# A change to a kernel

A Trainium2 kernel in raw Bass. Each change is traced through the code before it is run; then its result is given, and at the end why.

## The inputs

From the reference program:

~~~python
D_MODEL = 1024
BATCH = 1
SEQ = 256
DEPTH = 2
A_QK_DIM = 64
A_V_DIM = 2 * A_QK_DIM
A_WIDTH = D_MODEL // 2
A_HEADS = A_WIDTH // A_V_DIM
Q_BLOCK = 128
ROPE_THETA = 10000.0
POOL_WINDOWS = (2, 4, 8, 16)
B_WIDTH = D_MODEL // 2
POOL_GROUP = B_WIDTH // len(POOL_WINDOWS)
AB_IN = 3 * A_WIDTH + B_WIDTH
C_DIM = 128
C_HEADS = D_MODEL // C_DIM
C_IN = 4 * D_MODEL
CHUNK = 64
D_FF = ((8 * D_MODEL // 3 + 255) // 256) * 256
ALPHA = (2 * DEPTH) ** 0.25
BETA = (8 * DEPTH) ** -0.25
LN_EPS = 1e-5
N_AB = (DEPTH + 1) // 2
N_C = DEPTH // 2
kernel_name = "diffattn_pool_hgrn2_macaron_deepnorm"
_drawn_inputs = setup_inputs
def setup_inputs(seed: int = 0) -> dict:
    key = jax.random.key(seed)
    ks = jax.random.split(key, 20)
    def n(k, shape, s):
        return jax.random.normal(k, shape, jnp.float32) * s
    x = n(ks[0], (BATCH, SEQ, D_MODEL), 1.0)
    offsets = jax.random.randint(ks[1], (BATCH, 1), 0, 4096, dtype=jnp.int32)
    positions = offsets + jnp.arange(SEQ, dtype=jnp.int32)[None, :]
    return {
        "x": x,
        "positions": positions,
        "ln_gain": 1.0 + n(ks[2], (DEPTH, 3, D_MODEL), 0.05),
        "ln_bias": n(ks[3], (DEPTH, 3, D_MODEL), 0.02),
        "ffn1_w_in": n(ks[4], (DEPTH, D_MODEL, 2 * D_FF), D_MODEL ** -0.5),
        "ffn1_w_out": n(ks[5], (DEPTH, D_FF, D_MODEL), BETA * D_FF ** -0.5),
        "ffn2_w_in": n(ks[6], (DEPTH, D_MODEL, 2 * D_FF), D_MODEL ** -0.5),
        "ffn2_w_out": n(ks[7], (DEPTH, D_FF, D_MODEL), BETA * D_FF ** -0.5),
        "ab_w_in": n(ks[8], (N_AB, D_MODEL, AB_IN), D_MODEL ** -0.5),
        "ab_w_o": n(ks[9], (N_AB, A_WIDTH + B_WIDTH, D_MODEL), BETA * (A_WIDTH + B_WIDTH) ** -0.5),
        "diff_lambda": n(ks[10], (N_AB, 4, A_QK_DIM), 0.1),
        "diff_subln": 1.0 + n(ks[11], (N_AB, A_V_DIM), 0.05),
        "pool_w": n(ks[12], (N_AB, len(POOL_WINDOWS), POOL_GROUP, POOL_GROUP), POOL_GROUP ** -0.5),
        "pool_scale": 1.0 + n(ks[13], (N_AB, B_WIDTH), 0.1),
        "c_w_in": n(ks[14], (N_C, D_MODEL, C_IN), D_MODEL ** -0.5),
        "c_w_o": n(ks[15], (N_C, D_MODEL, D_MODEL), BETA * D_MODEL ** -0.5),
        "c_norm": 1.0 + n(ks[16], (N_C, C_DIM), 0.05),
        "hgrn_gamma": n(ks[17], (DEPTH, D_MODEL), 0.1),
    }
def setup_inputs(seed=0):
    import zlib
    import numpy as np
    out = dict(_drawn_inputs(seed))
    spreads = {}
    factors = {'diff_subln': 5.021, 'pool_scale': 2.676, 'c_norm': 5.266, 'hgrn_gamma': 8.0}
    for name, (base, spread) in spreads.items():
        noise = np.random.default_rng([zlib.crc32(name.encode()), seed]).standard_normal(out[name].shape)
        drawn = base * np.exp(spread * noise) if base else spread * noise
        out[name] = __import__('jax').numpy.asarray(drawn.astype(out[name].dtype))
    for name, factor in factors.items():
        out[name] = (out[name] * factor).astype(out[name].dtype)
    return out
~~~

## The kernel

This version passes the check below. Parts that the changes do not touch are left out, as marked.

~~~python
from contextlib import ExitStack
import concourse.bass as bass
from concourse import mybir
ALU = mybir.AluOpType
ACT = mybir.ActivationFunctionType
AX = mybir.AxisListType
F32 = mybir.dt.float32
F32R = mybir.dt.float32r
I32 = mybir.dt.int32
U8 = mybir.dt.uint8
P = 128
D = 1024
SEQ = 256
TT = SEQ // P
KB = D // P
# ... lines 16 to 22 left out
UNIT = 2048
RAW = 3
RING = 6
# ... lines 26 to 28 left out
DEPTH = 2
ALPHA = (2 * DEPTH) ** 0.25
LN_EPS = 1e-5
LAMBDA_INIT = 0.2
# ... lines 33 to 43 left out
ORDER = ("F0", "AB", "F1", "F2", "C", "F3")
def build(nc, x, positions, ln_gain, ln_bias, ffn1_w_in, ffn1_w_out, ffn2_w_in, ffn2_w_out, ab_w_in, ab_w_o,
          diff_lambda, diff_subln, pool_w, pool_scale, c_w_in, c_w_o, c_norm, hgrn_gamma, consts, out):
    with ExitStack() as ctx:
        def sb(name, shape, dt=F32):
            return ctx.enter_context(nc.sbuf_tensor(name, shape, dt))
        def sem(name):
            return ctx.enter_context(nc.semaphore(name))
        raw = sb("raw", [P, RAW, UNIT])
        w_hi = sb("w_hi", [P, RING, UNIT], F32R)
        w_lo = sb("w_lo", [P, RING, UNIT], F32R)
        x_tok = sb("x_tok", [P, TT, D])
        xT_hi = sb("xT_hi", [P, KB, SEQ], F32R)
        xT_lo = sb("xT_lo", [P, KB, SEQ], F32R)
        hT_hi = sb("hT_hi", [P, 2, 512], F32R)
        hT_lo = sb("hT_lo", [P, 2, 512], F32R)
        ffn_tok = sb("ffn_tok", [P, 2, TT, FC])
        ln_gb = sb("ln_gb", [P, 2, D])
        arena = sb("arena", [P, 8704])
        decay = sb("decay", [P, N_DECAY, P], F32R)
        level_mask = sb("level_mask", [P, NL, P], U8)
        ident = sb("ident", [P, P])
        causal = sb("causal", [P, P])
        stats = sb("stats", [P, TT, 2, 6])
        mv = sb("mv", [P, TT, 2])
        veps = sb("veps", [P, TT])
        rstd = sb("rstd", [P, TT])
        mhalf = sb("mhalf", [P, 8])
        cols = sb("cols", [P, 8])
        lam = sb("lam", [P, 8])
        sm_max = sb("sm_max", [P, TT, 2, 2])
        sm_sum = sb("sm_sum", [P, TT, 2, HEADS_A])
        sm_fac = sb("sm_fac", [P, TT, 4])
        eps_sum = sb("eps_sum", [P, TT, HEADS_A])
        pos_f = sb("pos_f", [P, TT])
        ssq = sb("ssq", [P, 2, 8])
        kq_own = sb("kq_own", [P, 2, TT, 2])
        pos_i = sb("pos_i", [P, TT], I32)
        psum = ctx.enter_context(nc.psum_tensor("psum", [P, 8, 512], F32))
        bank = [psum[:, i] for i in (0, 1, 4, 5, 2, 3, 6, 7)]
        pair = [psum[:, 2 * i:2 * i + 2] for i in (0, 2, 1, 3)]
        Y = [bank[0:2], bank[2:4]]
        G = bank[4:6]
# ... lines 87 to 94 left out
        y_done, var_ready, rstd_ready, x_ready = sem("y_done"), sem("var_ready"), sem("rstd_ready"), sem("x_ready")
        xT_done, xT_hi_ready, xT_lo_ready = sem("xT_done"), sem("xT_hi_ready"), sem("xT_lo_ready")
        dve_step, act_step, pool_step = sem("dve_step"), sem("act_step"), sem("pool_step")
        out_stored = sem("out_stored")
        S = {n: sem(n) for n in (
            "ab_tables_landed", "pool_tables_landed", "angles_ready", "sincos_ready", "lambda_products", "lambda_exps",
            "rope_done", "u_ready", "v_ready", "qkT_done", "qkT_ready",
            "scores_done", "maxima_ready", "probs_ready", "weights_ready", "weightsT_done", "weightsT_ready", "o_done",
            "eps_ready", "o_squares", "o_rms", "o_ready", "oT_done", "oT_hi", "oT_lo",
            "dT_done", "dT_ready", "poolT_done", "poolT_hi", "poolT_lo",
# ... lines 105 to 110 left out
        AB_CHUNKS = (0, 1, 2, 3)
# ... lines 112 to 116 left out
        for name, n in (("F0", FFN_UNITS), ("AB", 2 * len(AB_CHUNKS) + 4), ("F1", FFN_UNITS), ("F2", FFN_UNITS),
                        ("C", 2 * len(C_CHUNKS) + 4), ("F3", FFN_UNITS)):
            if name in ORDER:
# ... lines 120 to 125 left out
        NORMS = {"F0": (0, 0.5 / ALPHA), "AB": (1, 1.0 / ALPHA), "F1": (2, 0.5 / ALPHA),
                 "F2": (3, 0.5 / ALPHA), "C": (4, 1.0 / ALPHA), "F3": (5, 0.5 / ALPHA)}
        SILUS = {"F0": 0, "F1": 1, "F2": 2, "F3": 3}
        BEFORE_C = "F2" if "C" in ORDER else None
        BEFORE_AB = "F0" if "AB" in ORDER else None
        CHUNKS_BEFORE, n = {}, 0
        for name in ORDER:
# ... lines 133 to 136 left out
        for m, name in enumerate(ORDER):
            if name in FFN:
                kinds = "AB" + "ABO" * (NC - 1) + "Y"
            else:
                kinds = "AB" * len(AB_CHUNKS if name == "AB" else C_CHUNKS) + "OOOY"
            for kind in kinds:
# ... lines 143 to 148 left out
                else:
                    used_by.append((y_done, 4 * (m + 1), 0))
        block = ctx.enter_context(nc.Block())
        def region(a, *shape):
            n = 1
            for s in shape:
                n *= s
            v = arena[:, a:a + n]
            if len(shape) == 2:
                v = v.rearrange("p (a b) -> p a b", a=shape[0])
# ... lines 159 to 164 stand in the diff
        v_tok = region(1024, TT, 512)
        qk_rot = region(2048, 2, TT, 512)
        u_tok = region(2048, TT, 512)
        qT = region(4096, HEADS_A, SEQ)
        dT = region(5120, 4, SEQ)
# ... lines 170 to 179 left out
        wts = [ln_gb[:, 0, 0:256].rearrange("p (h k) -> p h k", h=2),
               ln_gb[:, 0, 512:1024].rearrange("p (h k) -> p h k", h=2)]
        wT = [ln_gb[:, 1, 0:256].rearrange("p (h b f) -> p h b f", h=2, b=1),
              ln_gb[:, 1, 512:1024].rearrange("p (h b f) -> p h b f", h=2, b=2)]
# ... lines 184 to 199 left out
        gam = region(1536, 2, D)
        lb_tmp = region(7168, D)
# ... lines 202 to 205 left out
        def _(sp):
            def load_gate_up(n, n_static, w, kh, c):
                load_halves(n, n_static, w, kh, 2, 0, c)
            def load_halves(n, n_static, w, kh, parts, g0, c):
                if not (type(n) is int and n < RAW):
                    sp.wait_ge(lo_ready, n - RAW + 1)
                dst = raw[:, n_static % RAW].rearrange("p (k g f) -> p k g f", k=4, g=2)
                src = w.rearrange("(k p) (g f) -> p k g f", p=P, g=parts)
                for g in range(2):
                    sp.dma_start(dst[:, :, g], src[:, 4 * kh:4 * kh + 4, g0 + g, bass.ds(c * FC, FC)]
                                 ).then_inc(raw_landed[n_static % RAW], 16)
            def load_rows(n, n_static, w, c):
                sp.wait_ge(lo_ready, n - RAW + 1)
                for k in range(2):
                    sp.dma_start(raw[:, n_static % RAW, k * D:(k + 1) * D], w[bass.ds((2 * c + k) * P, P), :]
                                 ).then_inc(raw_landed[n_static % RAW], 16)
            for name in ORDER:
                s0 = phases[name]
                if name in FFN:
# ... lines 225 to 228 left out
                    if s0 == 0:
                        sp.dma_start(x_tok[:, 1], x[0, P:2 * P]).then_inc(x_landed[1], 16)
# ... lines 231 to 233 left out
                    with sp.Fori(0, NPAIR) as i:
                        for par in range(2):
                            a = s0 + 5 + 3 * par
                            for kh in range(2):
                                load_gate_up(i * 6 + (a + kh), a + kh, wi, kh, i * 2 + (2 + par))
                            load_rows(i * 6 + (a + 2), a + 2, wo, i * 2 + (1 + par))
# ... lines 240 to 244 left out
                else:
                    w_in, w_out, order = ((ab_w_in[0], ab_w_o[0], AB_CHUNKS) if name == "AB"
                                          else (c_w_in[0], c_w_o[0], C_CHUNKS))
                    for j, c in enumerate(order):
                        for kh in range(2):
# ... lines 250 to 253 left out
                            sp.wait_ge(lo_ready, n - RAW + 1)
                            for k in range(0, 4, 2):
                                sp.dma_start(
                                    raw[:, n % RAW, k * 512:(k + 2) * 512].rearrange("p (k f) -> p k f", k=2),
                                    w_in.rearrange("(k p) f -> p k f", p=P)[:, 4 * kh + k:4 * kh + k + 2,
                                                                            c * 512:(c + 1) * 512]
                                ).then_inc(raw_landed[n % RAW], 16)
# ... lines 261 to 272 stand in the diff
            def step(ins):
                steps[0] += 1
                ins.then_inc(act_step, 1)
                act.wait_ge(act_step, steps[0])
            def split_hi(n, i=None):
                slot, use = n % RAW, n // RAW
                if n >= N_UNITS:
                    return
                if i is None:
                    act.wait_ge(raw_landed[slot], 32 * (use + 1))
# ... lines 283 to 285 left out
                else:
                    used, value, per_iteration = used_by[n - RING]
                    act.wait_ge(raw_landed[slot], i * (32 * RING // RAW) + 32 * (use + 1))
                    act.wait_ge(used, i * per_iteration + value)
                nc.scalar.copy(w_hi[:, n % RING], raw[:, slot]).then_inc(hi_ready, 1)
# ... lines 291 to 298 left out
            def ffn_hidT(name, c, par):
                act.wait_ge(hidT_done, c + (SILUS[name] * NH + 1))
                nc.scalar.copy(hT_hi[:, par], T[0]).then_inc(hidT_hi, 1)
            def ffn(name, m):
# ... lines 303 to 328 left out
                with act.Fori(0, NPAIR) as i:
                    for par in range(2):
                        n, c = s0 + 8 + 3 * par, i * 2 + (2 + par)
# ... lines 332 to 335 left out
                        ffn_hidT(name, c, par)
# ... lines 337 to 425 left out
            def mix_c(m):
# ... lines 427 to 429 left out
                for g in range(GROUPS):
                    par = g % 2
                    for slot, (j, t) in enumerate(SLOTS[g]):
# ... lines 433 to 446 left out
                        else:
# ... lines 448 to 451 left out
                            nc.scalar.copy(val[:, par, t], src[:, 0:256]).then_inc(S["val_ready"], 1)
# ... lines 453 to 486 left out
            def log_decay(g):
                par = g % 2
# ... lines 489 to 492 left out
                nc.scalar.copy(hT_hi[:, par].rearrange("p (t f) -> p t f", t=TT), logf).then_inc(S["logf_hi"], 1)
# ... lines 494 to 522 left out
            act.dma_start(x_tok[:, 0], x[0, 0:P]).then_inc(x_landed[0], 16)
# ... lines 524 to 527 left out
            for m, name in enumerate(ORDER):
# ... lines 529 to 535 left out
        def _(dve):
            steps = [0]
            def step(ins):
                steps[0] += 1
                ins.then_inc(dve_step, 1)
                dve.wait_ge(dve_step, steps[0])
            def split_lo(n, i=None):
# ... lines 543 to 545 left out
                nc.vector.tensor_tensor(w_lo[:, n % RING], raw[:, n % RAW], w_hi[:, n % RING].bitcast(F32),
                                        ALU.subtract).then_inc(lo_ready, 1)
            def xT_split(m, t):
                for h in range(2):
                    dve.wait_ge(xT_hi_ready, 4 * m + 2 * t + h + 1)
                    dst = (slice(None), slice(4 * h, 4 * h + 4), slice(t * P, (t + 1) * P))
                    nc.vector.tensor_tensor(xT_lo[dst], T[h].rearrange("p (k f) -> p k f", k=4),
                                            xT_hi[dst].bitcast(F32), ALU.subtract).then_inc(xT_lo_ready, 1)
            def norm_stats(name, t):
                n, factor = NORMS[name]
                y = Y if name in FFN else Y_MIX[name]
                for h in range(2):
                    dve.wait_ge(y_done, 4 * n + 2 * t + h + 1)
                    xs = x_tok[:, t, h * 512:(h + 1) * 512]
# ... lines 560 to 566 stand in the diff
                dve.wait_ge(gb_landed, 32 * (n + 1))
                for h in range(2):
                    xs = x_tok[:, t, h * 512:(h + 1) * 512]
                    ins = nc.vector.scalar_tensor_tensor(out=xs, in0=xs, scalar=mv[:, t, 0:1],
# ... lines 571 to 584 stand in the diff
                norm_scale(name, t)
            def ffn_hidden(name, t, g, nth, hid):
                dve.wait_ge(silu_ready, nth + (2 * SILUS[name] * NC + 1))
                nc.vector.tensor_tensor(hid, g[:, FC:2 * FC], ffn_tok[:, 0, t], ALU.mult).then_inc(hid_ready, 1)
            def ffn_hidT(name, c, par):
                dve.wait_ge(hidT_hi, c + (SILUS[name] * NH + 1))
                nc.vector.tensor_tensor(hT_lo[:, par], T[0], hT_hi[:, par].bitcast(F32),
                                        ALU.subtract).then_inc(hidT_lo, 1)
            def ffn(name, m):
# ... lines 594 to 598 left out
                if m:
                    norm(ORDER[m - 1], 1)
# ... lines 601 to 628 left out
                with dve.Fori(0, NPAIR) as i:
                    for par in range(2):
                        n, c = s0 + 8 + 3 * par, i * 2 + (2 + par)
# ... lines 632 to 635 left out
                        ffn_hidT(name, c, par)
                n, c = s0 + FFN_UNITS - 1, NC - 1
                if name == BEFORE_AB:
                    head_constants()
                split_lo(n)
                split_lo(n + 1)
                ffn_hidden(name, 0, G[0], c * 2, ffn_tok[:, 1, 0])
                split_lo(n + 2)
# ... lines 644 to 653 stand in the diff
                                        tile_half(hT_hi[:, 0], t).bitcast(F32), ALU.subtract).then_inc(hidT_lo, 1)
            def rope_tables():
                dve.wait_ge(S["ab_tables_landed"], 16 * 5)
                step(nc.vector.tensor_copy(pos_f[:], pos_i[:]))
                a3 = ang[:, 0].rearrange("p (t f) -> p t f", t=TT)
                for t in range(TT):
                    step(nc.vector.tensor_scalar(a3[:, t], invf, pos_f[:, t:t + 1], None, ALU.mult))
                step(nc.vector.tensor_scalar(ang[:, 1], ang[:, 0], 0.15915494309189535, ROUND, ALU.mult, ALU.add))
                step(nc.vector.tensor_scalar(ang[:, 2], ang[:, 1], ROUND, None, ALU.subtract))
                src = ang[:, 0]
                for part in (TWO_PI_1, TWO_PI_2, TWO_PI_3):
                    step(nc.vector.scalar_tensor_tensor(out=ang[:, 3], in0=ang[:, 2], scalar=-part, in1=src,
                                                        op0=ALU.mult, op1=ALU.add))
                    src = ang[:, 3]
                step(nc.vector.tensor_scalar(ang[:, 4], ang[:, 3], 3.1415925, -3.1415925, ALU.min, ALU.max))
                step(nc.vector.tensor_scalar(ang[:, 1], ang[:, 4], -1.0, None, ALU.mult))
                step(nc.vector.tensor_tensor(ang[:, 1], ang[:, 1], ang[:, 4], ALU.max))
                nc.vector.tensor_scalar(ang[:, 5], ang[:, 1], -1.0, 1.5707963267948966, ALU.mult, ALU.add
                                        ).then_inc(S["angles_ready"], 1)
                for a in range(2):
                    ins = nc.vector.tensor_tensor_reduce(out=ang[:, 2], in0=lamv[:, 2 * a], in1=lamv[:, 2 * a + 1],
                                                         scale=1.0, scalar=0.0, op0=ALU.mult, op1=ALU.add,
                                                         accum_out=lam[:, a:a + 1])
                    if a == 0:
                        step(ins)
                    else:
                        ins.then_inc(S["lambda_products"], 1)
            def head_constants():
                dve.wait_ge(S["lambda_exps"], 1)
                step(nc.vector.tensor_tensor(lam[:, 4:5], lam[:, 3:4], lam[:, 2:3], ALU.subtract))
                step(nc.vector.tensor_scalar(lam[:, 5:6], lam[:, 4:5], LAMBDA_INIT, None, ALU.subtract))
                factor = (1.0 - LAMBDA_INIT) * P ** 0.5
                step(nc.vector.tensor_scalar(cols[:, 0:1], cols[:, 0:1], factor, None, ALU.mult))
            def rope(i, t):
# ... lines 688 to 692 left out
                cs = sincos[:, 1, t].unsqueeze(1).to_broadcast([P, 8, 32])
                for a in range(2):
                    nc.vector.tensor_tensor(o[:, :, a], g[:, :, a], cs, ALU.mult)
                if 2 * t + i:
                    dve.wait_ge(S["rope_done"], 2 * t + i)
                for a in range(2):
                    ins = nc.vector.tensor_tensor(tmp[:, :, a], g[:, :, 1 - a], sn, ALU.mult)
                step(ins)
                nc.vector.tensor_tensor(o[:, :, 0], o[:, :, 0], tmp[:, :, 0], ALU.subtract)
                nc.vector.tensor_tensor(o[:, :, 1], o[:, :, 1], tmp[:, :, 1], ALU.add).then_inc(S["rope_done"], 1)
            def mix_ab(m):
                s0 = phases["AB"]
                xT_split(m, 0)
                norm(ORDER[m - 1], 1)
# ... lines 707 to 728 left out
                for g in range(4):
                    dve.wait_ge(S["poolT_hi"], 2 * (g // 2) + 2)
                    nc.vector.scalar_tensor_tensor(
                        out=xT_lo[:, 4 + g], in0=bank[4 + g // 2][:, (g % 2) * SEQ:(g % 2 + 1) * SEQ],
                        scalar=cols[:, 2 + g:3 + g], in1=xT_hi[:, 4 + g].bitcast(F32),
                        op0=ALU.mult, op1=ALU.subtract).then_inc(S["poolT_lo"], 1)
                split_lo(s0 + AHEAD + 8)
                split_lo(s0 + AHEAD + 9)
                for t in range(TT):
                    dve.wait_ge(S["o_rms"], t + 1)
                    nc.vector.tensor_tensor(o_tok[:, t].rearrange("p (h f) -> p h f", h=4),
                                            T[t].rearrange("p (h f) -> p h f", h=4),
                                            ssq[:, 1, 4 * t:4 * t + 4].unsqueeze(2).to_broadcast([P, 4, P]),
                                            ALU.mult).then_inc(S["o_ready"], 1)
                split_lo(s0 + AHEAD + 10)
                for t in range(TT):
                    dve.wait_ge(S["oT_hi"], t + 1)
                    nc.vector.scalar_tensor_tensor(
                        out=xT_lo[:, 0:4, t * P:(t + 1) * P], in0=bank[2 + t].rearrange("p (h f) -> p h f", h=4),
                        scalar=cols[:, 0:1], in1=xT_hi[:, 0:4, t * P:(t + 1) * P].bitcast(F32),
                        op0=ALU.mult, op1=ALU.subtract).then_inc(S["oT_lo"], 1)
# ... lines 750 to 761 left out
            def weights(it):
                hp, t = it // 2, it % 2
                hs = slice(2 * hp, 2 * hp + 2)
# ... lines 765 to 789 left out
            def lower_bound(part):
                cs = slice(part * 256, (part + 1) * 256)
# ... lines 792 to 797 left out
            def mix_c(m):
# ... lines 799 to 801 left out
                for g in range(GROUPS):
                    par = g % 2
                    for slot, (j, t) in enumerate(SLOTS[g]):
# ... lines 805 to 808 left out
                        if g == 0 and slot == 0:
                            dve.wait_ge(x_ready, 4 * m)
                            nc.vector.tensor_copy(ln_gb[:], gam).then_inc(S["bound_ready"], 1)
# ... lines 812 to 815 left out
                        if j == 0:
# ... lines 817 to 823 left out
                            nc.vector.scalar_tensor_tensor(out=f, in0=f, scalar=1e-18, in1=lb,
                                                           op0=ALU.max, op1=ALU.add).then_inc(S["f_ready"], 1)
                            for h in range(2):
                                hs = slice(h * P, (h + 1) * P)
# ... lines 828 to 865 left out
            def head_factors(hd):
# ... lines 867 to 869 left out
                nc.vector.tensor_tensor(fac[:, 0], fac[:, 0],
                                        bass.AP(a.tensor, a.offset, [a.ap[0], (3 * P, 2), (1, P)]), ALU.mult)
                for l, half in enumerate(LEVELS):
# ... lines 873 to 875 left out
                    o = bass.AP(a.tensor, a.offset, [a.ap[0], (2 * half, SEQ // (2 * half)), (2 * P + half, 2),
                                                     (1, half)])
                    ins = nc.vector.tensor_tensor(v, v, o, ALU.mult)
                    if l in (2, NL - 1):
                        ins.then_inc(S["factors_ready"], 1)
            def head_scores(hd):
                if hd:
                    dve.wait_ge(S["head_done"], hd)
                for t in range(TT):
                    own = kq_own[:, (hd // 2) % 2, t, hd % 2:hd % 2 + 1]
                    ins = nc.vector.tensor_scalar(scT[:, t], ident[:], own, None, ALU.mult)
                step(ins)
                lead = 4
                order = [(l, 0) for l in range(lead)]
                for l in range(NL):
                    order += [(l + lead, 0)] * (l + lead < NL) + [(l, 1)]
                written = {}
                for l, t in order:
# ... lines 894 to 905 left out
            def head_out(hd):
# ... lines 907 to 909 left out
                for t in range(TT):
                    col = 2 * (hd % 2) + t
                    nc.vector.scalar_tensor_tensor(
                        out=o_half[hd // 4][:, t, (hd % 4) * P:(hd % 4 + 1) * P], in0=bank[1][:, t * P:(t + 1) * P],
                        scalar=ssq[:, 1, col:col + 1], in1=gate[:, g % 2, t, (hd % 2) * P:(hd % 2 + 1) * P],
                        op0=ALU.mult, op1=ALU.mult).then_inc(S["head_ready"], 1)
            def oT_split(p):
# ... lines 917 to 919 left out
                nc.vector.scalar_tensor_tensor(out=dst, in0=bank[0], scalar=cols[:, 1:2], in1=src.bitcast(F32),
                                               op0=ALU.mult, op1=ALU.subtract).then_inc(S["headT_lo"], 1)
# ... lines 922 to 924 left out
            for m, name in enumerate(ORDER):
                if name == "AB":
                    mix_ab(m)
                elif name == "C":
# ... lines 929 to 935 stand in the diff
            def step(ins):
                steps[0] += 1
                ins.then_inc(pool_step, 1)
                pool.wait_ge(pool_step, steps[0])
            step(nc.gpsimd.memset(mhalf[:], -0.5))
            def load_gb(n):
                l, j = divmod(n, 3)
                for a, src in enumerate((ln_gain, ln_bias)):
                    pool.dma_start(ln_gb[:, a], src[l, j:j + 1].to_broadcast([P, D])).then_inc(gb_landed, 16)
# ... lines 945 to 952 stand in the diff
            with nc.allow_non_contiguous_dma(reason="a few columns of parameters"):
                pool.dma_start(causal[:], consts[:, C_CAUSAL:C_CAUSAL + P]).then_inc(S["ab_tables_landed"], 16)
                pool.dma_start(pos_i[:], positions[0].rearrange("(t p) -> p t", p=P)
                               ).then_inc(S["ab_tables_landed"], 16)
# ... lines 957 to 968 left out
            for n, name in enumerate(ORDER):
                if name == "AB":
                    for t in range(TT):
                        pool.wait_ge(S["eps_ready"], t + 1)
                        pool.wait_ge(S["o_squares"], t + 1)
                        step(nc.gpsimd.tensor_tensor(ssq[:, 0, 4 * t:4 * t + 4], ssq[:, 0, 4 * t:4 * t + 4],
                                                     eps_sum[:, t], ALU.add))
# ... lines 976 to 978 left out
                if name == "C":
                    for hd in range(8):
                        pool.wait_ge(S["head_squares"], 2 * hd + 2)
                        cs = slice(2 * (hd % 2), 2 * (hd % 2) + 2)
                        step(nc.gpsimd.tensor_scalar(ssq[:, 0, cs], ssq[:, 0, cs], 1.0 / P, LN_EPS,
                                                     ALU.mult, ALU.add))
                        nc.gpsimd.tensor_tensor(ssq[:, 1, cs], ssq[:, 0, cs], mhalf[:, 0:2], ALU.pow
                                                ).then_inc(S["head_rms"], 1)
                    load_gb(n)
                norm(n)
                pool.wait_ge(x_ready, 4 * (n + 1))
                if n + 1 < len(ORDER) and ORDER[n + 1] in FFN:
                    load_gb(n + 1)
                if name == "AB":
                    pool.dma_start(stage.rearrange("p a b -> p (a b)"), consts[:, C_DECAY:C_END]
                                   ).then_inc(S["c_tables_landed"], 16)
                    for l in range(2):
                        pool.dma_start(gam[:, l], hgrn_gamma[l:l + 1].to_broadcast([P, D])
                                       ).then_inc(S["gamma_landed"], 16)
        @block.tensor
        def _(pe):
            def xT(m, t):
                for h in range(2):
                    if m:
                        pe.wait_ge(x_ready, 4 * (m - 1) + 2 * t + h + 1)
                    elif h == 0:
                        pe.wait_ge(x_landed[t], 16)
                    if t:
                        pe.wait_ge(xT_lo_ready, 4 * m + h + 1)
                    for k in range(4):
                        ins = nc.tensor.transpose(T[h][:, k * P:(k + 1) * P],
                                                  x_tok[:, t, (4 * h + k) * P:(4 * h + k + 1) * P], ident[:])
                    ins.then_inc(xT_done, 1)
            def three_passes(dst, a_hi, a_lo, b_hi, b_lo, first, last):
                nc.tensor.matmul(dst, a_hi, b_hi, start=first, stop=False)
                nc.tensor.matmul(dst, a_hi, b_lo, start=False, stop=False)
                return nc.tensor.matmul(dst, a_lo, b_hi, start=False, stop=last)
            FIRST, SECOND = range(4), range(4, KB)
            def project(n, i, t, g, blocks=range(KB)):
                for kh in range(2):
                    kks = [kk for kk in blocks if kk // 4 == kh]
                    if not kks:
                        continue
                    pe.wait_ge(lo_ready, n + kh + 1 if i is None else i * RING + (n + kh + 1))
                    slot = (n + kh) % RING
                    for kk in kks:
                        k, ts = kk % 4, slice(t * P, (t + 1) * P)
                        ins = three_passes(g, xT_hi[:, kk, ts], xT_lo[:, kk, ts],
                                           w_hi[:, slot, k * 512:(k + 1) * 512], w_lo[:, slot, k * 512:(k + 1) * 512],
                                           kk == 0, kk == KB - 1)
                    if kk == KB - 1:
                        ins.then_inc(chunk_done[t], 1)
                    elif t == TT - 1 and kk == 3:
                        ins.then_inc(unit_used, 1)
# ... lines 1033 to 1040 stand in the diff
                pe.wait_ge(xT_lo_ready, 4 * m + 4)
            def rows(n, i, t, a_hi, a_lo, first, last, free, y=Y, ks=(0, 1), hs=(0, 1)):
                pe.wait_ge(lo_ready, n + 1 if i is None else i * RING + (n + 1))
                slot = n % RING
                order = [(k, h) for h in hs for k in range(2)] if last else [(k, h) for k in ks for h in range(2)]
                for k, h in order:
                    cs = slice(k * D + h * 512, k * D + (h + 1) * 512)
                    ins = three_passes(y[t][h], a_hi(k), a_lo(k), w_hi[:, slot, cs], w_lo[:, slot, cs],
                                       first and k == 0, last and k == 1)
                    if last and k == 1:
                        ins.then_inc(y_done, 1)
                if free and not last and 1 in ks:
                    ins.then_inc(unit_used, 1)
            def down(name, n, i, c, par, t, first, last, ks=(0, 1), hs=(0, 1)):
                if t == 0 or last_chunk(c):
                    pe.wait_ge(hidT_lo, c + (SILUS[name] * NH + 1) + (t if last_chunk(c) else 0))
                o = t * P
                rows(n, i, t, lambda k: hT_hi[:, par, k * SEQ + o:k * SEQ + o + P],
                     lambda k: hT_lo[:, par, k * SEQ + o:k * SEQ + o + P], first, last, t == TT - 1, ks=ks, hs=hs)
            def last_chunk(c):
                return type(c) is int and c == NC - 1
            def hidden_T(name, readings, tiles=(0, 1)):
                for t, (nth, src) in zip(tiles, readings):
                    pe.wait_ge(hid_ready, nth + (2 * SILUS[name] * NC + 1))
                    for j in range(2):
                        ins = nc.tensor.transpose(T[0][:, j * SEQ + t * P:j * SEQ + (t + 1) * P],
                                                  src[:, j * P:(j + 1) * P], ident[:])
                ins.then_inc(hidT_done, 1)
            def ffn(name, m):
# ... lines 1070 to 1072 left out
                project(s0, None, 1, G[0])
                pe.wait_ge(hid_ready, hid + 2)
                project(s0 + 2, None, 1, G[1], FIRST)
                hidden_T(name, ((0, ffn_tok[:, 1, 0]), (2, ffn_tok[:, 1, 1])))
                project(s0 + 2, None, 1, G[1], SECOND)
                for t in range(TT):
                    down(name, s0 + 4, None, 0, 0, t, True, False)
                hidden_T(name, ((1, ffn_tok[:, 0, 0]), (3, ffn_tok[:, 0, 1])))
                with pe.Fori(0, NPAIR) as i:
                    for par in range(2):
                        n, c = s0 + 5 + 3 * par, i * 2 + (2 + par)
                        for t in range(TT):
                            pe.wait_ge(hid_ready, c * 2 + (hid - 1 + t))
                            project(n, i, t, G[t])
                        for t in range(TT):
                            down(name, n + 2, i, c - 1, (1 + par) % 2, t, False, False)
# ... lines 1089 to 1091 left out
                project(a, None, 0, G[0])
                pe.wait_ge(hid_ready, c * 2 + hid)
                project(a, None, 1, G[1], FIRST)
                down(name, a + 2, None, c - 1, 1, 0, False, False, (0,))
                hidden_T(name, ((c * 2, ffn_tok[:, 1, 0]),), (0,))
                down(name, a + 2, None, c - 1, 1, 0, False, False, (1,))
                down(name, a + 3, None, c, 0, 0, False, True)
                project(a, None, 1, G[1], SECOND)
                down(name, a + 2, None, c - 1, 1, 1, False, False, (0,))
                hidden_T(name, ((c * 2 + 1, ffn_tok[:, 1, 1]),), (1,))
                down(name, a + 2, None, c - 1, 1, 1, False, False, (1,))
                down(name, a + 3, None, c, 0, 1, False, True, hs=(0,))
                if m + 1 < len(ORDER):
                    xT(m + 1, 0)
                down(name, a + 3, None, c, 0, 1, False, True, hs=(1,))
            def mix_ab(m):
                s0 = phases["AB"]
                u0 = s0 + 2 * len(AB_CHUNKS)
                def scores(it):
                    hp, t = it // 2, it % 2
                    if it >= 2:
                        pe.wait_ge(S["weightsT_ready"], it - 1)
                    for h in range(2):
                        for c in range(2):
                            rs = slice(64 * c, 64 * c + 64)
# ... lines 1117 to 1128 left out
                def outputs(it):
                    hp, t = it // 2, it % 2
                    pe.wait_ge(S["weightsT_ready"], it + 1)
                    for h in range(2):
                        hs = slice((2 * hp + h) * P, (2 * hp + h + 1) * P)
                        for kb in range(t + 1):
                            ins = nc.tensor.matmul(T[t][:, hs], wT[t][:, h, kb], v_tok[:, kb, hs],
# ... lines 1136 to 1138 left out
                def out_rows(t, i, ks=(0, 1), hs=(0, 1)):
                    j = OUT_UNITS["AB"][i]
                    ts = slice(t * P, (t + 1) * P)
                    rows(u0 + i, None, t, lambda k: xT_hi[:, 2 * j + k, ts], lambda k: xT_lo[:, 2 * j + k, ts],
                         i == 0, i == 3, t == TT - 1, Y_MIX["AB"], ks, hs)
                first_chunks(m, s0)
                for j in range(2):
                    pe.wait_ge(S["rope_done"], j + 1)
                    project(s0 + 2 * j, None, 1, G[j])
                pe.wait_ge(S["rope_done"], 3)
                project(s0 + 4, None, 0, G[0])
# ... lines 1150 to 1155 left out
                project(s0 + 4, None, 1, G[1])
# ... lines 1157 to 1160 left out
                project(s0 + 6, None, 0, G[0], FIRST)
                weights_T(0)
                project(s0 + 6, None, 0, G[0], SECOND)
# ... lines 1164 to 1166 left out
                project(s0 + 6, None, 1, G[1], FIRST)
                weights_T(1)
                project(s0 + 6, None, 1, G[1], SECOND)
# ... lines 1170 to 1172 left out
                for g in range(4):
                    dst, us = bank[4 + g // 2][:, (g % 2) * SEQ:(g % 2 + 1) * SEQ], slice(g * P, (g + 1) * P)
# ... lines 1175 to 1284 left out
            def head_kqT(hd):
                g, hs = hd // 2, slice((hd % 2) * P, (hd % 2 + 1) * P)
# ... lines 1287 to 1299 left out
            def head_exponents(hd):
                g, hs = hd // 2, slice((hd % 2) * P, (hd % 2 + 1) * P)
# ... lines 1302 to 1313 left out
            def head_levels(hd):
                g, hs = hd // 2, slice((hd % 2) * P, (hd % 2 + 1) * P)
# ... lines 1316 to 1332 left out
            def head_outputs(hd):
                g, hs = hd // 2, slice((hd % 2) * P, (hd % 2 + 1) * P)
# ... lines 1335 to 1405 left out
~~~

## The check

Each version is built for the chip and then run in the instruction-level simulator with its race detector on. The run must end, and the outputs must be finite and agree with the reference within bounds. A version can fail by a data race, a semaphore race, a deadlock, NaN or inf, wrong values, a read of memory that it has not written, or a refusal by the build. The simulator fills memory that was never written with NaN and refuses most reads of bytes that still belong to an earlier tile.

## Change 1, to the kernel above

~~~diff
--- before.py
+++ after.py
@@ -159,6 +159,9 @@
             if len(shape) == 3:
                 v = v.rearrange("p (a b c) -> p a b c", a=shape[0], b=shape[1])
             return v
+        def columns(parts):
+            w = D // parts
+            return [slice(i * w, (i + 1) * w) for i in range(parts)]
         def tile_half(a, t):
             return a.rearrange("p (j t f) -> p j t f", j=2, t=TT)[:, :, t]
         kT = region(0, HEADS_A, SEQ)
@@ -261,12 +264,13 @@
                     for i, m in enumerate(OUT_UNITS[name]):
                         n = s0 + 2 * len(order) + i
                         load_rows(n, n, w_out, m)
-            for t in range(TT):
-                for h in range(2):
-                    sp.wait_ge(x_ready, 4 * len(ORDER) - 3 + 2 * t + h)
-                    sp.dma_start(out[0, t * P:(t + 1) * P, h * 512:(h + 1) * 512],
-                                 x_tok[:, t, h * 512:(h + 1) * 512]).then_inc(out_stored, 16)
-            sp.wait_ge(out_stored, 16 * 4)
+            scaled = 4 * len(ORDER) - 4
+            for t, parts in ((0, 2), (1, 4)):
+                for cs in columns(parts):
+                    scaled += 1
+                    sp.wait_ge(x_ready, scaled)
+                    sp.dma_start(out[0, t * P:(t + 1) * P, cs], x_tok[:, t, cs]).then_inc(out_stored, 16)
+            sp.wait_ge(out_stored, 16 * 6)
         @block.scalar
         def _(act):
             steps = [0]
@@ -560,7 +564,13 @@
                     step(nc.vector.scalar_tensor_tensor(out=xs, in0=y[t][h], scalar=factor, in1=xs,
                                                         op0=ALU.mult, op1=ALU.add))
                     step(nc.vector.bn_stats(stats[:, t, h], xs))
-                nc.vector.bn_aggr(mv[:, t], stats[:, t].rearrange("p a b -> p (a b)")).then_inc(var_ready, 1)
+                step(nc.vector.bn_aggr(mv[:, t], stats[:, t].rearrange("p a b -> p (a b)")))
+                nc.vector.tensor_scalar(veps[:, t:t + 1], mv[:, t, 1:2], 1.0, LN_EPS / ALPHA ** 2, ALU.mult, ALU.add
+                                        ).then_inc(var_ready, 1)
+            def final_norm(name, t):
+                norm_stats(name, t)
+                norm_gain(name, t)
+                norm_scale(name, t, columns(4))
             def norm_gain(name, t):
                 n = NORMS[name][0]
                 dve.wait_ge(var_ready, 2 * n + t + 1)
@@ -571,14 +581,12 @@
                                                          in1=ln_gb[:, 0, h * 512:(h + 1) * 512],
                                                          op0=ALU.subtract, op1=ALU.mult)
                 step(ins)
-            def norm_scale(name, t):
+            def norm_scale(name, t, parts=columns(2)):
                 n = NORMS[name][0]
                 dve.wait_ge(rstd_ready, 2 * n + t + 1)
-                for h in range(2):
-                    xs = x_tok[:, t, h * 512:(h + 1) * 512]
-                    nc.vector.scalar_tensor_tensor(out=xs, in0=xs, scalar=rstd[:, t:t + 1],
-                                                   in1=ln_gb[:, 1, h * 512:(h + 1) * 512],
-                                                   op0=ALU.mult, op1=ALU.add).then_inc(x_ready, 1)
+                for cs in parts:
+                    nc.vector.scalar_tensor_tensor(out=x_tok[:, t, cs], in0=x_tok[:, t, cs], scalar=rstd[:, t:t + 1],
+                                                   in1=ln_gb[:, 1, cs], op0=ALU.mult, op1=ALU.add).then_inc(x_ready, 1)
             def norm(name, t):
                 norm_stats(name, t)
                 norm_gain(name, t)
@@ -644,10 +652,11 @@
                 last_hidT(name, 0)
                 split_lo(n + 3)
                 norm_stats(name, 0)
+                norm_gain(name, 0)
                 ffn_hidden(name, 1, G[1], c * 2 + 1, ffn_tok[:, 1, 1])
-                norm_gain(name, 0)
+                norm_scale(name, 0, columns(2)[:1])
                 last_hidT(name, 1)
-                norm_scale(name, 0)
+                norm_scale(name, 0, columns(2)[1:])
             def last_hidT(name, t):
                 dve.wait_ge(hidT_hi, NC + t + SILUS[name] * NH)
                 nc.vector.tensor_tensor(tile_half(hT_lo[:, 0], t), tile_half(T[0], t),
@@ -929,7 +938,7 @@
                     mix_c(m)
                 else:
                     ffn(name, m)
-            norm(ORDER[-1], 1)
+            final_norm(ORDER[-1], 1)
         @block.gpsimd
         def _(pool):
             steps = [0]
@@ -945,8 +954,6 @@
             def norm(n):
                 for t in range(TT):
                     pool.wait_ge(var_ready, 2 * n + t + 1)
-                    step(nc.gpsimd.tensor_scalar(veps[:, t:t + 1], mv[:, t, 1:2], 1.0, LN_EPS / ALPHA ** 2,
-                                                 ALU.mult, ALU.add))
                     nc.gpsimd.tensor_tensor(rstd[:, t:t + 1], veps[:, t:t + 1], mhalf[:, 0:1], ALU.pow
                                             ).then_inc(rstd_ready, 1)
             pool.wait_ge(x_landed[TT - 1], 16)
@@ -1033,8 +1040,9 @@
             def first_chunks(m, n):
                 if m == 0:
                     xT(0, 0)
-                pe.wait_ge(xT_lo_ready, 4 * m + 2)
-                project(n, None, 0, G[0])
+                for h, blocks in enumerate((FIRST, SECOND)):
+                    pe.wait_ge(xT_lo_ready, 4 * m + 1 + h)
+                    project(n, None, 0, G[0], blocks)
                 project(n + 2, None, 0, G[1], FIRST)
                 xT(m, 1)
                 project(n + 2, None, 0, G[1], SECOND)
~~~

### Trace

1. The diff, hunk by hunk.
- H1: adds `columns(parts)`, slices of width `D // parts`.
- H2 (SP): final stores become 2 halves of tile 0 and 4 quarters of tile 1. Touches `x_ready`, `out_stored` (target 96), `x_tok`, `out`.
- H3 (DVE `norm_stats`): `bn_aggr` goes under `step`. A new `tensor_scalar` writes `veps[:, t]` from `mv[:, t, 1:2]` and carries `var_ready`. Adds `final_norm`.
- H4 (DVE `norm_scale`): takes `parts`, one `x_ready` increment per part.
- H5 (DVE `ffn` tail): `norm_gain(name, 0)` moves before `ffn_hidden`. `norm_scale(name, 0)` splits around `last_hidT(name, 1)`.
- H6: the last `norm` becomes `final_norm`.
- H7 (Pool `norm`): the `veps` write and its `step` are removed.
- H8 (PE `first_chunks`): the first `project` into `G[0]` splits into `FIRST` and `SECOND`, waiting on `xT_lo_ready` 4m+1 and 4m+2.

2. H2, H4, H6: do the `x_ready` counts name the right writes? Norms 0 to 4 give 2 tiles × 2 halves each, 20 in all. In F3, tile 0 gives 21 (columns 0:512) and 22 (512:1024), in that order by H5. `final_norm` gives 23 to 26 for 0:256, 256:512, 512:768, 768:1024. SP starts at `scaled = 20` and waits 21, 22, 23, 24, 25, 26 for exactly those slices. Only DVE increments `x_ready`, and the Trainium skill, "PSUM — Partial Sum Buffer", states that the VectorE queue is strict FIFO. Six DMAs × 16 = 96 matches `16 * 6`, and `out_stored` is waited on only at its full total. The destinations are disjoint. Pool's `pool.wait_ge(x_ready, 4 * (n + 1))` at n = 5 waits for 24 of 26. After it, `n + 1 < len(ORDER)` is false and the name is not "AB", so no DMA follows the weakened wait. PE's waits `4 * (m - 1) + 2 * t + h + 1` reach at most 20 and keep their meaning.

3. H3: is the new instruction legal and ordered? It is an fp32 SBUF `[128, 1]` input and output with two immediates, the form `rope_tables` uses on DVE. It reads `mv[:, t]` after `step(bn_aggr)`, which waits on `dve_step`. Its successor in program order is `norm_gain`'s `dve.wait_ge(var_ready, 2 * n + t + 1)`, so the `mv[:, t, 0:1]` scalar read lies behind both. `var_ready` still rises once per (n, t): 1, 2, …, 12. The added `step` sits in `norm_stats`, whose printed calls are all outside `Fori`, so the static `steps[0]` count stays exact.

4. H3, H7: can DVE overwrite `veps[:, t]` in norm n+1 while Pool's pow of norm n still reads it? Pool reads at `tensor_tensor(rstd…, veps…).then_inc(rstd_ready, 1)`. DVE passes `dve.wait_ge(rstd_ready, 2 * n + t + 1)` in `norm_scale(n, t)` before reaching `norm_stats` of n+1. For n = 0, t = 1 that wait is 2, in the next phase's `norm(ORDER[m - 1], 1)`, ahead of that phase's tail. The overwrite is therefore behind the completed read. The first read is behind `pool.wait_ge(var_ready, 2 * n + t + 1)`, now raised by the `veps` writer itself.

5. H7: what goes with the removed block? Only one `pool_step` increment and wait per tile, which guarded Pool's own `veps` write. `mhalf` stays behind `step(memset)`. Consecutive pows write different `rstd` columns. The rewrite of `rstd[:, t]` in norm n+1 follows `pool.wait_ge(x_ready, 4 * (n + 1))`, which covers all four reads of norm n. That includes the delayed second half of H5.

6. H5: deadlock? The new DVE order is `norm_stats(0)`, `norm_gain(0)`, `ffn_hidden(1)`, scale half 0, `last_hidT(1)`, scale half 1.
- `norm_gain` waits on `var_ready` (own engine) and `gb_landed` 32(n+1). For an FFN phase `load_gb(n)` is issued after `x_ready` 4n, already met; the first load is in lines left out.
- Scale half 0 waits on `rstd_ready` 2n+1. Pool needs `var_ready` 2n+1 only.
- `last_hidT(1)` needs PE's `hidden_T(…, (1,))`, which needs `hid_ready` from `ffn_hidden(1)`, issued earlier.
- PE's `xT(m + 1, 0)` waits `x_ready` 4m+1 and 4m+2. It comes after `down(…, 1, False, True, hs=(0,))`, which needs `hidT_lo` from `last_hidT(1)`, and that precedes scale half 1.

No wait points forward in its own chain.

7. H5: same-engine neighbours on `x_tok[:, 0]`. `norm_gain` ends in `step(ins)`, so both scale halves read completed data. The halves touch disjoint columns. `ffn_hidden` and `last_hidT` touch `ffn_tok`, `G[1]`, `T[0]`, `hT_hi` and `hT_lo`, not `x_tok`.

8. H5: does `xT(m + 1, 0)` h = 0 overwrite `T[0]` before `last_hidT(name, 1)` has read it? Before the change `x_ready` 4m+1 came after that read. It now comes before, so that order is lost. The other path is `down`: for the last chunk, `pe.wait_ge(hidT_lo, c + (SILUS[name] * NH + 1) + t)`. With t = 1 this is c+2 above the base. In-loop `ffn_hidT` for chunk c−1 raises the count to base + c, `last_hidT(0)` to c+1, and `last_hidT(1)` to c+2. This wait is executed in `down(name, a + 3, None, c, 0, 1, False, True, hs=(0,))`, directly before `xT(m + 1, 0)`. ACT's read of `T[0]` is covered too, since `last_hidT` waits `hidT_hi` `NC + t`, which equals c+1+t. The transposes stay behind both readers.

9. H8: are the operands ready? `xT_split(m, 0)` raises `xT_lo_ready` to 4m+1 for blocks 0:4 and 4m+2 for blocks 4:8, each after `xT_hi_ready`. `FIRST` reads `xT_hi/lo[:, 0:4, 0:128]` behind 4m+1, and `SECOND` reads `[:, 4:8]` behind 4m+2. For m = 0 these are 1 and 2; for m = 5, 21 and 22. Weights: `lo_ready` n+1 for slot n % 6, then n+2.

10. H8: accumulation and increments. `start` is at kk = 0 only and `stop` at kk = 7, with no PE instruction between the two calls. `FIRST` ends at kk = 3 with t = 0, so no increment fires. `SECOND` fires `chunk_done[0]` once, as before.

11. H8: bank conflict from the earlier start? `G[0]` = `bank[4]` = psum bank 2. While it is written, ACT and DVE may still read `T[1]`. The definition of `T` is left out. The printed `ffn` keeps `G[1]`'s group open across `xT(m, 1)` and `G` results pending across `hidden_T`, and `Y` holds `bank[0:4]`, so `T` lies outside `G`. Earlier readers of `G[0]`: `ffn_hidden(name, 0, G[0], …)` precedes `xT_split` h = 0 on DVE. In the mix phases, `norm_stats(·, 0)` precedes the `x_ready` values that `xT(m, 0)` waited for. `norm_stats(·, 1)` follows `xT_split(m, 0)` entirely, so its relation to `G[0]` is the same under 4m+1 and 4m+2. `Y_MIX` and the tail of `mix_c` are left out.

12. Weighing. No printed line leaves a fault: the counts in steps 2, 3 and 10 agree, and the arithmetic of `veps` is the same expression. The riskiest new access is the transpose into `T[0]` in `xT(m + 1, 0)`, which lost its order through `x_ready`. It is closed by `pe.wait_ge(hidT_lo, c + (SILUS[name] * NH + 1) + (t if last_chunk(c) else 0))` in the preceding `down`. Second is the earlier write of `G[0]`, closed by `xT_lo_ready` 4m+1 and DVE order. The forecast is a pass.

Verdict before the run: it passes the check (chance of passing: 86 in 100).

### Result

The version passed the check.

## Why change 1 passed

A near version failed with a data race:

~~~text
PsumBankConflict: PSUM bank conflict (core 0): DVE READ(psum) and the earlier PE WRITE(psum) both use PSUM bank 5, partitions 0-31, and nothing orders them: the earlier instruction is PE instruction #4570 and engine DVE is only synchronized with PE instructions through #4564.
Prior Instruction I-6639 :  PE Matmult out=[dt.float32@psum_set+2816:[[4096, 128], [1, 256]]] in=[dt.float32r@w_hi_set+3840:[[12288, 128], [1, 256]], dt.float32r@hT_lo_set+384:[[1024, 128], [1, 128]]] start_tensor_calc=False stop_tensor_calc=True tile_size=(128, 128) tile_position=(0, 0)  update:S[y_done]++1
[cut]
~~~

From that version to this one (the hunks that bear on the fault; one other is left out):

~~~diff
--- before.py
+++ after.py
@@ -565,22 +565,9 @@
                                                         op0=ALU.mult, op1=ALU.add))
                     step(nc.vector.bn_stats(stats[:, t, h], xs))
-                variance(t, 2)
-            def variance(t, parts):
-                step(nc.vector.bn_aggr(mv[:, t], stats[:, t, 0:parts].rearrange("p a b -> p (a b)")))
+                step(nc.vector.bn_aggr(mv[:, t], stats[:, t].rearrange("p a b -> p (a b)")))
                 nc.vector.tensor_scalar(veps[:, t:t + 1], mv[:, t, 1:2], 1.0, LN_EPS / ALPHA ** 2, ALU.mult, ALU.add
                                         ).then_inc(var_ready, 1)
             def final_norm(name, t):
-                n, factor = NORMS[name]
-                for c, cs in enumerate(columns(4)):
-                    if c != 1:
-                        dve.wait_ge(y_done, 4 * n + 3 + c // 2 + c // 3)
-                        ys = slice(0, 512) if c == 0 else cs
-                        xs = x_tok[:, t, ys]
-                        y = Y[t][c // 2][:, 256 * (c % 2):256 * (c % 2) + ys.stop - ys.start]
-                        step(nc.vector.scalar_tensor_tensor(out=xs, in0=y, scalar=factor, in1=xs,
-                                                            op0=ALU.mult, op1=ALU.add))
-                    ins = nc.vector.bn_stats(stats[:, t, c], x_tok[:, t, cs])
-                step(ins)
-                variance(t, 4)
+                norm_stats(name, t)
                 norm_gain(name, t)
                 norm_scale(name, t, columns(4))
@@ -1061,24 +1048,22 @@
                 project(n + 2, None, 0, G[1], SECOND)
                 pe.wait_ge(xT_lo_ready, 4 * m + 4)
-            def rows(n, i, t, a_hi, a_lo, first, last, free, y=Y, ks=(0, 1), hs=(0, 1), quarters=False):
+            def rows(n, i, t, a_hi, a_lo, first, last, free, y=Y, ks=(0, 1), hs=(0, 1)):
                 pe.wait_ge(lo_ready, n + 1 if i is None else i * RING + (n + 1))
                 slot = n % RING
-                parts = [(h, 0, 512) for h in hs] if not quarters else [(h, q, 256) for h in hs for q in (0, 256)]
-                order = [(k, p) for p in parts for k in range(2)] if last else [(k, p) for k in ks for p in parts]
-                for k, (h, q, w) in order:
-                    cs = slice(k * D + h * 512 + q, k * D + h * 512 + q + w)
-                    ins = three_passes(y[t][h][:, q:q + w], a_hi(k), a_lo(k), w_hi[:, slot, cs], w_lo[:, slot, cs],
-                                       first and k == 0, last and k == 1 and q + w == 512)
+                order = [(k, h) for h in hs for k in range(2)] if last else [(k, h) for k in ks for h in range(2)]
+                for k, h in order:
+                    cs = slice(k * D + h * 512, k * D + (h + 1) * 512)
+                    ins = three_passes(y[t][h], a_hi(k), a_lo(k), w_hi[:, slot, cs], w_lo[:, slot, cs],
+                                       first and k == 0, last and k == 1)
                     if last and k == 1:
                         ins.then_inc(y_done, 1)
                 if free and not last and 1 in ks:
                     ins.then_inc(unit_used, 1)
-            def down(name, n, i, c, par, t, first, last, ks=(0, 1), hs=(0, 1), quarters=False):
+            def down(name, n, i, c, par, t, first, last, ks=(0, 1), hs=(0, 1)):
                 if t == 0 or last_chunk(c):
                     pe.wait_ge(hidT_lo, c + (SILUS[name] * NH + 1) + (t if last_chunk(c) else 0))
                 o = t * P
                 rows(n, i, t, lambda k: hT_hi[:, par, k * SEQ + o:k * SEQ + o + P],
-                     lambda k: hT_lo[:, par, k * SEQ + o:k * SEQ + o + P], first, last, t == TT - 1, ks=ks, hs=hs,
-                     quarters=quarters)
+                     lambda k: hT_lo[:, par, k * SEQ + o:k * SEQ + o + P], first, last, t == TT - 1, ks=ks, hs=hs)
             def last_chunk(c):
                 return type(c) is int and c == NC - 1
@@ -1124,9 +1109,8 @@
                 hidden_T(name, ((c * 2 + 1, ffn_tok[:, 1, 1]),), (1,))
                 down(name, a + 2, None, c - 1, 1, 1, False, False, (1,))
-                ends = m + 1 == len(ORDER)
                 down(name, a + 3, None, c, 0, 1, False, True, hs=(0,))
-                if not ends:
+                if m + 1 < len(ORDER):
                     xT(m + 1, 0)
-                down(name, a + 3, None, c, 0, 1, False, True, hs=(1,), quarters=ends)
+                down(name, a + 3, None, c, 0, 1, False, True, hs=(1,))
             def mix_ab(m):
                 s0 = phases["AB"]
~~~

The final norm is the fragile place. `final_norm` quarters only the SBUF work, `norm_scale(name, t, columns(4))`; its PSUM read stays in `norm_stats`, behind `dve.wait_ge(y_done, 4 * n + 2 * t + h + 1)`. For n = 5, t = 1, h = 1 that is 24, raised by the last matmul into the whole of `Y[1][1]` = `bank[3]` = PSUM bank 5.

The near version split that bank with `quarters=ends`, so `y_done` 24 meant columns 0:256 and 25 meant 256:512. The matmul in the message writes offset 2816 = 5 × 512 + 256, the second quarter. The DVE reader is likely the c = 2 `scalar_tensor_tensor`, which waits `4 * n + 3 + c // 2 + c // 3` = 24 and reads columns 0:256. The gap from #4564 to #4570 fits that quarter's 2 × 3 matmuls.

The rule is in the Trainium skill, "PSUM — Partial Sum Buffer": two engines on one bank × quadrant collide even at disjoint columns. The message agrees.

A second place comes from the code: `x_ready` 4m+1 now precedes `last_hidT(name, 1)`, and the `hidT_lo` wait in the preceding `down` keeps `xT(m + 1, 0)` off `T[0]`; its removal is not run. Neither version is run on a chip here.

The trace in hindsight. Step 11 cites the wrong function: the lines that keep `G[1]`'s group open across `xT(m, 1)` are in `first_chunks`, while the printed `ffn` keeps it open across `hidden_T`. Step 10's "no PE instruction" holds for matmuls and transposes only, because H8's second `pe.wait_ge(xT_lo_ready, 4 * m + 1 + h)` stands between the two calls. Step 8 decided it, with the `hidT_lo` wait at c+2 above the base; step 2's counts (20, 21 to 26, 96) recompute.

No step tested the `y_done` wait behind `final_norm`'s read of `Y[1][1]`, the place where the near version broke.

Left-out lines carried step 3 (successor of `norm_stats` in the mix phases), step 6 (first `load_gb`), step 8 (`NH`, ACT's last copies of `T[0]`) and step 11 (`T`, `Y_MIX`, the order in the mix tails and at the head of `ffn`). The pass settles these for the simulator: no conflict on `G[0]` or `T[0]` was reported.

To carry over. When a kernel's tail is cut into finer column pieces, check whether any piece is smaller than a PSUM bank: a DVE read must be ordered against every matmul into that bank × quadrant, not only those into its own columns. When an increment moves earlier on one engine, list the reads it used to follow and find the wait that still covers each.
